# Input projection: the rotary matmul and the prompt key transpose are issued one block later

A Trainium2 kernel in raw Bass, reviewed for correctness before it was run.

## The reference

~~~python
import jax
import jax.numpy as jnp
from jax import lax
import numpy as np
D_MODEL = 1024
BATCH = 1
SEQ = 128
DEPTH = 2
DEC_BATCH = 1
DEC_SEQ = 512
PAST_LEN = 128
GRID_W = 64
EPS = 1e-6
ADA_CHUNKS = 6
GLA_W = D_MODEL // 4
GLA_DK = 64
GLA_DV = 64
GLA_HEADS = GLA_W // GLA_DV
GLA_RANK = 16
GLA_NORMALIZER = 16.0
GLA_CHUNK = 64
CONV_W = D_MODEL // 4
CONV_GROUPS = 4
CONV_K = 31
HEAD_DIM = 64
ATT_W = D_MODEL // 2
ATT_HEADS = ATT_W // HEAD_DIM
ATT_KV_HEADS = 2
ATT_GROUP = ATT_HEADS // ATT_KV_HEADS
Q_BLOCK = 128
ROPE_THETA = 10000.0
MIX_W = GLA_W + CONV_W + ATT_W
IN_SIZES = (GLA_HEADS * GLA_DK, GLA_HEADS * GLA_DK, GLA_W, GLA_W, GLA_RANK, GLA_RANK,
            CONV_W, CONV_W, ATT_W, ATT_KV_HEADS * HEAD_DIM, ATT_KV_HEADS * HEAD_DIM)
IN_COLS = sum(IN_SIZES)
PEER_HEADS = 8
PEER_NKEYS = 128
PEER_EXPERTS = PEER_NKEYS * PEER_NKEYS
PEER_DKEY = 128
PEER_TOPK = 16
TOKEN_BLOCK = 128
kernel_name = 'hymba_gla_conformer_gqa_peer_diffusion_step'
def rms_norm(x, g):
    xf = x.astype(jnp.float32)
    y = xf * lax.rsqrt(jnp.mean(xf * xf, axis=-1, keepdims=True) + EPS)
    return (y * g.astype(jnp.float32)).astype(x.dtype)
def group_layer_norm(u, g, b):
    bsz, t, ch = u.shape
    uf = u.astype(jnp.float32).reshape(bsz, t, CONV_GROUPS, ch // CONV_GROUPS)
    d = uf - jnp.mean(uf, axis=-1, keepdims=True)
    y = (d * lax.rsqrt(jnp.mean(d * d, axis=-1, keepdims=True) + EPS)).reshape(bsz, t, ch)
    return (y * g.astype(jnp.float32) + b.astype(jnp.float32)).astype(u.dtype)
def rope_axis(x, pos):
    m = x.shape[-1] // 2
    freqs = ROPE_THETA ** (-jnp.arange(m, dtype=jnp.float32) / m)
    ang = pos.astype(jnp.float32)[:, None] * freqs[None, :]
    cos = jnp.cos(ang)[None, :, None, :]
    sin = jnp.sin(ang)[None, :, None, :]
    xf = x.astype(jnp.float32)
    x1, x2 = xf[..., :m], xf[..., m:]
    return jnp.concatenate([x1 * cos - x2 * sin, x1 * sin + x2 * cos], axis=-1).astype(x.dtype)
def rope_2d(x):
    t = x.shape[1]
    rows = t // GRID_W
    pos = jnp.arange(rows * GRID_W)
    half = x.shape[-1] // 2
    return jnp.concatenate([rope_axis(x[..., :half], pos // GRID_W),
                            rope_axis(x[..., half:], pos % GRID_W)], axis=-1)
def attend(q, k, v):
    bsz, t = q.shape[:2]
    nb = t // Q_BLOCK
    qb = q.reshape(bsz, nb, Q_BLOCK, ATT_KV_HEADS, ATT_GROUP, HEAD_DIM).transpose(1, 0, 2, 3, 4, 5)
    def block(qi):
        s = jnp.einsum('bqkgd,bskd->bkgqs', qi, k).astype(jnp.float32)
        p = jax.nn.softmax(s, axis=-1).astype(v.dtype)
        return jnp.einsum('bkgqs,bskd->bqkgd', p, v)
    o = lax.map(block, qb)
    return o.transpose(1, 0, 2, 3, 4, 5).reshape(bsz, t, ATT_W)
def gla_chunk_scan(q, k, v, log_a, s0):
    bsz, t, nh, _ = q.shape
    n = t // GLA_CHUNK
    def chunks(z):
        return z.astype(jnp.float32).reshape(bsz, n, GLA_CHUNK, nh, z.shape[-1]).transpose(1, 0, 3, 2, 4)
    qc, kc, vc = chunks(q), chunks(k), chunks(v)
    bc = jnp.cumsum(chunks(log_a), axis=-2)
    lower = jnp.tril(jnp.ones((GLA_CHUNK, GLA_CHUNK), dtype=bool))
    def step(state, inp):
        qi, ki, vi, bi = inp
        q_dec = qi * jnp.exp(bi)
        k_dec = ki * jnp.exp(-bi)
        a = jnp.where(lower, jnp.einsum('bhid,bhjd->bhij', q_dec, k_dec), 0.0)
        o = jnp.einsum('bhij,bhje->bhie', a, vi) + jnp.einsum('bhid,bhde->bhie', q_dec, state)
        b_last = bi[:, :, -1, :]
        state = state * jnp.exp(b_last)[..., None] + jnp.einsum(
            'bhjd,bhje->bhde', ki * jnp.exp(b_last[:, :, None, :] - bi), vi)
        return state, o
    state, o = lax.scan(step, s0.astype(jnp.float32), (qc, kc, vc, bc))
    o = o.transpose(1, 0, 3, 2, 4).reshape(bsz, t, nh, v.shape[-1])
    return o.astype(q.dtype), state
def dwconv(u, w, b):
    ch = u.shape[-1]
    y = lax.conv_general_dilated(u, w[:, None, :].astype(u.dtype), (1,), [(CONV_K // 2, CONV_K // 2)],
                                 dimension_numbers=('NWC', 'WIO', 'NWC'), feature_group_count=ch)
    return y + b
def peer(h, wq, sub_keys, peer_u, peer_v):
    bsz, t, d = h.shape
    flat = h.reshape(-1, TOKEN_BLOCK, d)
    def block(xb):
        n = xb.shape[0]
        qry = (xb @ wq).reshape(n, PEER_HEADS, 2, PEER_DKEY // 2)
        s1 = jnp.einsum('nhd,hkd->nhk', qry[:, :, 0], sub_keys[:, 0]).astype(jnp.float32)
        s2 = jnp.einsum('nhd,hkd->nhk', qry[:, :, 1], sub_keys[:, 1]).astype(jnp.float32)
        v1, i1 = lax.top_k(s1, PEER_TOPK)
        v2, i2 = lax.top_k(s2, PEER_TOPK)
        cand = (v1[..., :, None] + v2[..., None, :]).reshape(n, PEER_HEADS, PEER_TOPK * PEER_TOPK)
        cidx = (i1[..., :, None] * PEER_NKEYS + i2[..., None, :]).reshape(n, PEER_HEADS, PEER_TOPK * PEER_TOPK)
        sc, pos = lax.top_k(cand, PEER_TOPK)
        idx = jnp.take_along_axis(cidx, pos, axis=-1)
        g = jax.nn.softmax(sc, axis=-1)
        act = jax.nn.gelu(jnp.einsum('nd,nhkd->nhk', xb, peer_u[idx]).astype(jnp.float32), approximate=False)
        w = (g * act).astype(xb.dtype)
        return jnp.einsum('nhk,nhkd->nd', w, peer_v[idx])
    return lax.map(block, flat).reshape(bsz, t, d)
def trunk_layer(x, cvec, p, l, ctx):
    bsz, t, _ = x.shape
    m = jax.nn.silu(cvec) @ p['ada_w'][l] + p['ada_b'][l]
    m = m.reshape(m.shape[:-1] + (1, ADA_CHUNKS, D_MODEL))
    shift1, scale1, gate1, shift2, scale2, gate2 = [m[..., i, :] for i in range(ADA_CHUNKS)]
    h = rms_norm(x, p['norm1_g'][l]) * (1 + scale1) + shift1
    proj = h @ p['w_in'][l]
    gq, gk, gv, gg, gaf, gab, cval, cgate, aq, ak, av = jnp.split(
        proj, np.cumsum(IN_SIZES)[:-1].tolist(), axis=-1)
    def heads(z, dh):
        return z.reshape(bsz, t, -1, dh)
    la_f = jax.nn.log_sigmoid((gaf @ p['gla_a_w_f'][l] + p['gla_a_b_f'][l]).astype(jnp.float32)) / GLA_NORMALIZER
    la_b = jax.nn.log_sigmoid((gab @ p['gla_a_w_b'][l] + p['gla_a_b_b'][l]).astype(jnp.float32)) / GLA_NORMALIZER
    qg = heads(gq, GLA_DK) * (GLA_DK ** -0.5)
    kg = heads(gk, GLA_DK)
    vg = heads(gv, GLA_DV)
    if ctx is None:
        s0_f = jnp.zeros((bsz, GLA_HEADS, GLA_DK, GLA_DV), jnp.float32)
        s0_b = s0_f
    else:
        s0_f, s0_b = ctx[2], ctx[3]
    o_f, s_f = gla_chunk_scan(qg, kg, vg, heads(la_f, GLA_DK), s0_f)
    o_b, s_b = gla_chunk_scan(jnp.flip(qg, 1), jnp.flip(kg, 1), jnp.flip(vg, 1),
                              jnp.flip(heads(la_b, GLA_DK), 1), s0_b)
    o_gla = rms_norm(o_f + jnp.flip(o_b, 1), p['gla_norm_g'][l]) * jax.nn.silu(heads(gg, GLA_DV))
    o_gla = o_gla.reshape(bsz, t, GLA_W)
    u = cval * jax.nn.sigmoid(cgate)
    u = dwconv(u, p['conv_w'][l], p['conv_b'][l])
    u = jax.nn.silu(group_layer_norm(u, p['conv_norm_g'][l], p['conv_norm_b'][l]))
    qa = rms_norm(heads(aq, HEAD_DIM), p['q_norm_g'][l])
    ka = rms_norm(heads(ak, HEAD_DIM), p['k_norm_g'][l])
    va = heads(av, HEAD_DIM)
    if ctx is None:
        keys, vals = ka, va
    else:
        qa = rope_2d(qa)
        keys = jnp.concatenate([ctx[0], rope_2d(ka)], axis=1)
        vals = jnp.concatenate([ctx[1], va], axis=1)
    qa = (qa * (HEAD_DIM ** -0.5)).reshape(bsz, t, ATT_KV_HEADS, ATT_GROUP, HEAD_DIM)
    o_att = attend(qa, keys, vals)
    mix = jnp.concatenate([o_gla, u, o_att], axis=-1) @ p['w_out'][l]
    x = x + gate1 * mix
    h2 = rms_norm(x, p['norm2_g'][l]) * (1 + scale2) + shift2
    x = x + gate2 * peer(h2, p['peer_wq'][l], p['peer_keys'][l], p['peer_u'][l], p['peer_v'][l])
    return x, ka, va, s_f.astype(x.dtype), s_b.astype(x.dtype)
def setup_inputs(seed: int = 0) -> dict:
    key = jax.random.key(seed)
    ks = jax.random.split(key, 32)
    def nrm(k, shape, s):
        return jax.random.normal(k, shape, jnp.float32) * s
    def gain(k, shape):
        return 1.0 + 0.02 * jax.random.normal(k, shape, jnp.float32)
    return {
        'x_prompt': nrm(ks[0], (BATCH, SEQ, D_MODEL), 1.0),
        'x_sample': nrm(ks[1], (DEC_BATCH, DEC_SEQ, D_MODEL), 1.0),
        'c': nrm(ks[2], (DEC_BATCH, D_MODEL), 1.0),
        'cache_k': nrm(ks[3], (DEC_BATCH, DEPTH, PAST_LEN, ATT_KV_HEADS, HEAD_DIM), 1.0),
        'cache_v': nrm(ks[4], (DEC_BATCH, DEPTH, PAST_LEN, ATT_KV_HEADS, HEAD_DIM), 1.0),
        'state_gla': nrm(ks[5], (DEC_BATCH, DEPTH, 2, GLA_HEADS, GLA_DK, GLA_DV), 1.0),
        'c_ctx': nrm(ks[6], (D_MODEL,), 1.0),
        'ada_w': nrm(ks[7], (DEPTH, D_MODEL, ADA_CHUNKS * D_MODEL), 0.5 * D_MODEL ** -0.5),
        'ada_b': nrm(ks[8], (DEPTH, ADA_CHUNKS * D_MODEL), 0.02),
        'norm1_g': gain(ks[9], (DEPTH, D_MODEL)),
        'norm2_g': gain(ks[10], (DEPTH, D_MODEL)),
        'w_in': nrm(ks[11], (DEPTH, D_MODEL, IN_COLS), D_MODEL ** -0.5),
        'gla_a_w_f': nrm(ks[12], (DEPTH, GLA_RANK, GLA_HEADS * GLA_DK), GLA_RANK ** -0.5),
        'gla_a_b_f': nrm(ks[13], (DEPTH, GLA_HEADS * GLA_DK), 0.02),
        'gla_a_w_b': nrm(ks[14], (DEPTH, GLA_RANK, GLA_HEADS * GLA_DK), GLA_RANK ** -0.5),
        'gla_a_b_b': nrm(ks[15], (DEPTH, GLA_HEADS * GLA_DK), 0.02),
        'gla_norm_g': gain(ks[16], (DEPTH, GLA_HEADS, GLA_DV)),
        'conv_w': nrm(ks[17], (DEPTH, CONV_K, CONV_W), CONV_K ** -0.5),
        'conv_b': nrm(ks[18], (DEPTH, CONV_W), 0.02),
        'conv_norm_g': gain(ks[19], (DEPTH, CONV_W)),
        'conv_norm_b': nrm(ks[20], (DEPTH, CONV_W), 0.02),
        'q_norm_g': gain(ks[21], (DEPTH, HEAD_DIM)),
        'k_norm_g': gain(ks[22], (DEPTH, HEAD_DIM)),
        'w_out': nrm(ks[23], (DEPTH, MIX_W, D_MODEL), MIX_W ** -0.5),
        'peer_wq': nrm(ks[24], (DEPTH, D_MODEL, PEER_HEADS * PEER_DKEY), D_MODEL ** -0.5),
        'peer_keys': nrm(ks[25], (DEPTH, PEER_HEADS, 2, PEER_NKEYS, PEER_DKEY // 2), (PEER_DKEY // 2) ** -0.5),
        'peer_u': nrm(ks[26], (DEPTH, PEER_EXPERTS, D_MODEL), D_MODEL ** -0.5),
        'peer_v': nrm(ks[27], (DEPTH, PEER_EXPERTS, D_MODEL), 0.5),
    }
def reference(x_prompt, x_sample, c, cache_k, cache_v, state_gla, c_ctx, ada_w, ada_b, norm1_g, norm2_g,
              w_in, gla_a_w_f, gla_a_b_f, gla_a_w_b, gla_a_b_b, gla_norm_g, conv_w, conv_b,
              conv_norm_g, conv_norm_b, q_norm_g, k_norm_g, w_out, peer_wq, peer_keys, peer_u, peer_v):
    p = {'ada_w': ada_w, 'ada_b': ada_b, 'norm1_g': norm1_g, 'norm2_g': norm2_g, 'w_in': w_in,
         'gla_a_w_f': gla_a_w_f, 'gla_a_b_f': gla_a_b_f, 'gla_a_w_b': gla_a_w_b, 'gla_a_b_b': gla_a_b_b,
         'gla_norm_g': gla_norm_g, 'conv_w': conv_w, 'conv_b': conv_b, 'conv_norm_g': conv_norm_g,
         'conv_norm_b': conv_norm_b, 'q_norm_g': q_norm_g, 'k_norm_g': k_norm_g, 'w_out': w_out,
         'peer_wq': peer_wq, 'peer_keys': peer_keys, 'peer_u': peer_u, 'peer_v': peer_v}
    x = x_prompt
    ks_, vs_, sts_ = [], [], []
    for l in range(DEPTH):
        x, k_l, v_l, sf_l, sb_l = trunk_layer(x, c_ctx, p, l, None)
        ks_.append(k_l)
        vs_.append(v_l)
        sts_.append(jnp.stack([sf_l, sb_l], axis=1))
    y_prompt = x
    new_cache_k = jnp.stack(ks_, axis=1)
    new_cache_v = jnp.stack(vs_, axis=1)
    new_state_gla = jnp.stack(sts_, axis=1)
    x = x_sample
    for l in range(DEPTH):
        ctx = (cache_k[:, l], cache_v[:, l], state_gla[:, l, 0], state_gla[:, l, 1])
        x, _, _, _, _ = trunk_layer(x, c, p, l, ctx)
    y_sample = x
    return (y_prompt, y_sample, new_cache_k, new_cache_v, new_state_gla)
_drawn_inputs = setup_inputs
def setup_inputs(seed=0):
    import zlib
    import numpy as np
    out = dict(_drawn_inputs(seed))
    spreads = {}
    factors = {'cache_k': 4.191,
     'cache_v': 3.635,
     'state_gla': 7.217,
     'norm2_g': 3.152,
     'gla_a_b_f': 8.0,
     'gla_a_b_b': 7.613,
     'gla_norm_g': 7.266,
     'conv_b': 5.72,
     'conv_norm_g': 7.351,
     'conv_norm_b': 7.608,
     'q_norm_g': 8.0,
     'k_norm_g': 3.31}
    for name, (base, spread) in spreads.items():
        noise = np.random.default_rng([zlib.crc32(name.encode()), seed]).standard_normal(out[name].shape)
        drawn = base * np.exp(spread * noise) if base else spread * noise
        out[name] = jnp.asarray(drawn.astype(out[name].dtype))
    for name, factor in factors.items():
        out[name] = (out[name] * factor).astype(out[name].dtype)
    return out
~~~

## The kernel before

This version passed the check below.

Parts that the change does not touch are left out, as marked.

~~~python
import numpy as np
import concourse.bass as bass
from concourse import mybir
from contextlib import ExitStack
F32 = mybir.dt.float32
U32 = mybir.dt.uint32
BF16 = mybir.dt.bfloat16
ALU = mybir.AluOpType
ACT = mybir.ActivationFunctionType
AX = mybir.AxisListType
P = 128
D = 1024
KT = D // P
DEPTH = 2
N_SAMPLE, N_PROMPT = 512, 128
NTOK = N_SAMPLE + N_PROMPT
NT = NTOK // P
NT_S = N_SAMPLE // P
CHUNK = 64
NCH = NTOK // CHUNK
TAPS = 31
PAD = TAPS // 2
EPS = 1e-6
NCOLS = 2336
GQ0, GK0, GV0, GG0, GA0, CV0, CG0, AQ0, AK0, AV0 = 0, 256, 512, 768, 1024, 1056, 1312, 1568, 2080, 2208
HEADS, TOPK, NKEYS = 8, 16, 128
EXPERTS = NKEYS * NKEYS
WRING = 3
RING = 8
DIAGS = 4
LIVE = 4
T = 40
C_ID, C_MEAN, C_ROT, C_DUP, C_MASK, C_COS, C_SIN, C_SCAN, C_IOTA, C_ONE, C_EYE2 = (
    0, 128, 256, 384, 640, 896, 1408, 1920, 2560, 2576, 2578)
C_END = 2642
HALF = P // 2
R_CB, R_CNG, R_CNB, R_GLG, R_ABF, R_ABB, R_QG, R_KG, R_END = 62, 64, 66, 68, 70, 72, 74, 75, 76
def group_of(t):
    return 0 if t < NT_S else 1
def build(nc, x_prompt, x_sample, c, cache_k, cache_v, state_gla, c_ctx, ada_w, ada_b, norm1_g, norm2_g,
# ... lines 41 to 44 left out
    with ctx:
        def sb(name, shape, dt=F32):
            return ctx.enter_context(nc.sbuf_tensor(name, shape, dt))
        def sem(name):
            return ctx.enter_context(nc.semaphore(name))
        CST = sb("constants", [P, C_END])
        X = sb("residual", [P, NT, D])
# ... lines 52 to 93 left out
        A = sb("arena", [P, 37680])
# ... lines 95 to 104 left out
        HT = at3(6144, KT, NTOK)
# ... lines 106 to 108 left out
        SQ = at(19456, NTOK)
        SD = at(20096, NTOK)
        RT = at(20736, N_SAMPLE)
        CK = at(21248, P)
        KC = at(21376, P)
        CV = at3(21504, 2, NTOK)
        CG = at3(22784, 2, NTOK)
        AQ = at3(24064, 4, NTOK)
        AK = at(26624, NTOK)
        GA = A[0:32, 27264:27904]
        GK = at3(27904, 2, NTOK)
        GQ = at3(29184, 2, NTOK)
        GG = at3(30464, 2, NTOK)
        UPW = N_SAMPLE + N_PROMPT + 4 * PAD
        UP = at3(31744, 2, UPW)
        VT = at3(33144, NT, 384)
        vec_rows = A[0:R_END, 24064:24192]
        CX = at3(11264, 2, NTOK)
        CVAL = at(12544, P)
        KOUT = at(12672, P)
        MIX = at3(6144, KT, NTOK)
        KTD = at3(16512, 2, 768)
        PR = at3(18432, 2, NTOK)
        PRT = at3(19712, 2, NTOK)
        OTOK = at(20992, 512)
        LZ = at3(21504, 4, NTOK)
        ST = [A[:, i:i + 1408].rearrange("p (s e) -> p s e", s=11) for i in (16384, 17792, 19200, 27904)]
        LA = at3(0, 4, NTOK)
        KK = LZ
        QD = at3(12800, 4, NTOK)
        KD = [at(i, NTOK) for i in (26624, 27264, 31744, 32384)]
        KKT = A[:, 35064:37624].rearrange("p (i t f) -> p i t f", i=4, t=NT)
        ATM = A[:, 25472:26496].rearrange("p (r h d i) -> p r h d i", r=2, h=2, d=2)
        OG = at3(21504, 2, NTOK)
        OSQ = at3(22784, 2, NTOK)
        OSD = at3(24064, 2, NTOK)
        CSQ = at3(2560, 2, NTOK)
        WOUT = [at3(0, 4, D), at3(12288, 4, D)]
        TMP = at(34168, D)
        gain2 = at(35192, D)
        xsq = at(11264, D)
        UR = at3(0, RING, D)
        VR = at3(8192, RING, D)
        WQ = at3(16384, KT, D)
        H2 = at3(26624, 2, D)
        H2T = at3(28672, KT, P)
        KRAW = at3(32000, HEADS, P)
        QT = at(29824, P)
        SCC = at3(29952, 2, NKEYS)
        SC2 = at3(30208, 2, NKEYS)
        CAND = at(30464, 256)
        CAND2 = at(30720, 256)
        OH = at(30976, 512)
        DG = at3(31488, DIAGS, HALF)
        KEYS = at3(24576, HEADS, 256)
        PS = ctx.enter_context(nc.psum_tensor("ps", [P, 8, 512], F32))
        PSF = PS[:, :, :].rearrange("p b n -> p (b n)")
# ... lines 166 to 169 left out
        S = {n: sem(n) for n in (
# ... lines 171 to 204 left out
        PH = 3
# ... lines 206 to 208 left out
        BLOCKS = ([(CG[:, 0, :], P, CG0), (CV[:, 0, :], P, CV0), (CG[:, 1, :], P, CG0 + P), (CV[:, 1, :], P, CV0 + P)]
# ... lines 210 to 214 left out
        NB = len(BLOCKS)
        WIDE = 4
        CHUNKS = [(0, 512 * n) for n in range(WIDE, 12)] + [(1, 512 * n) for n in range(12)]
        NC = len(CHUNKS)
        COLS = range(8, 8 + WIDE)
        FIRST_MOD = 3
# ... lines 221 to 224 left out
        IN_PROJECT = NB - FIRST_MOD
# ... lines 226 to 228 left out
        DECAY_AT, EXP_AT, PRODUCT_AT = (12, 16, 23, 30), (16, 20, 27, 34), (20, 27, 34, 38)
# ... lines 230 to 234 left out
        scratch = nc.dram_tensor("modulation_rows", (DEPTH, 2, 6 * D), F32, kind="Internal").ap()
        UNITS = [(AK, R_KG)] + [(AQ[:, j, :], R_QG) for j in range(4)]
        NU = len(UNITS)
        STEPS = [(t, h) for t in range(NT) for h in range(8)]
        NS = len(STEPS)
# ... lines 240 to 254 left out
        UPD = updates()
        NUPD = len(UPD)
        EARLY_TAPS = 18
        VBANK = (4, 5, 6)
        SEGS = ((0, N_SAMPLE, 0), (N_SAMPLE, N_PROMPT, N_SAMPLE + 2 * PAD))
        N_OUT = 10
        GROUPS = range(2)
# ... lines 262 to 436 left out
                    pool.indirect_dma_start(UR[:, k % RING, :], None, u_rows,
                                            bass.IndirectOffsetOnAxis(ap=rows[:, g % LIVE, k:k + 1], axis=0))\
                        .then_inc(u_in[k % RING], 16)
                def gather_v(g, k):
                    n = T * l + g
                    if n * TOPK + k >= RING:
                        pool.wait_ge(S["v_free"], n * TOPK + k + 1 - RING)
                    pool.indirect_dma_start(VR[:, k % RING, :], None, v_rows,
                                            bass.IndirectOffsetOnAxis(ap=rows[:, g % LIVE, k:k + 1], axis=0))\
                        .then_inc(v_in[k % RING], 16)
                for k in range(TOPK):
                    gather_u(0, k)
                for g in range(T):
                    for k in range(TOPK):
                        if g + 1 < T:
                            gather_u(g + 1, k)
                        gather_v(g, k)
                phase_end(pool, PH * l + 3)
        @block.tensor
        def _(pe):
            def mm(out, lhsT, rhs, start=True, stop=True):
                return pe.matmul(out, lhsT, rhs, start=start, stop=stop)
            def wide(out, lhsT, rhs, start=True, stop=True):
                mm(out[:, 0:512], lhsT, rhs[:, 0:512], start, stop)
                return mm(out[:, 512:NTOK], lhsT, rhs[:, 512:NTOK], start, stop)
            def keep_busy(bank, n):
                for _ in range(n):
                    mm(PS[:, bank, :], ident, cos_t)
            def start():
                pe.wait_ge(S["const_in"], 16)
                for t in range(2):
                    h_transposes(0, t)
                pe.wait_ge(S["cond_ready"], 2)
                pe.wait_ge(S["adab_in"], 16)
                for n in range(WIDE):
                    pe.wait_ge(wide_in[n], 16)
                    for k in range(KT):
                        for j in range(4):
                            mm(PS[32 * j:32 * j + 32, 4 + n, 0:P], cond_s[:, k, :], wide_slab[n][:, k, P * j:P * j + P],
                               k == 0, False)
                    for j in range(4):
                        m = mm(PS[32 * j:32 * j + 2, 4 + n, 0:P], CST[0:1, C_ONE:C_ONE + 2],
                               ada_bias[:, 512 * n + P * j:512 * n + P * j + P], False, True)
                    m.then_inc(S["m_ps"], 1)
                for n in range(WIDE):
                    pe.wait_ge(S["m_row_done"], n + 1)
                    turn_rows(m_first[:, n, :], 4 + n)
            def turn_rows(rows_of, bank):
                m = mm(PS[:, bank, 256:264].rearrange("p (j g) -> p j g", j=4), rows_of,
                       ident.rearrange("p (j c) -> p j c", j=4)[:, :, 0:2])
                m.then_inc(S["mc_ps"], 1)
            def mod_chunk(bank, n):
                pe.wait_ge(slab_in, 64 * (n + 1))
                pe.wait_ge(S["m_row_done"], WIDE + n)
                if n - 1 in COLS:
                    turn_rows(m_chunk, bank)
                    pe.wait_ge(S["mc_done"], n - COLS[0])
                for k in range(KT):
                    for j in range(4):
                        mm(PS[32 * j:32 * j + 32, bank, 0:P], cond_s[:, k, :],
                           ada_slab[j // 2][:, k, P * (j % 2):P * (j % 2) + P], k == 0, False)
                for j in range(4):
                    m = mm(PS[32 * j:32 * j + 2, bank, 0:P], CST[0:1, C_ONE:C_ONE + 2],
                           ada_slab[j // 2][0:1, KT, P * (j % 2):P * (j % 2) + P], False, True)
                m.then_inc(S["m_ps"], 1)
            def h_transposes(l, t):
                pe.wait_ge(S["h_ready"], NT * l + t + 1)
                if t >= 2:
                    pe.wait_ge(S["ht_act"], NT * l + t - 1)
                    pe.wait_ge(S["ht_dve"], NT * l + t - 1)
                for k in range(KT):
                    m = pe.transpose(pair(t % 2)[:, P * k:P * k + P], hbuf[:, t % 2, P * k:P * k + P], ident)
                m.then_inc(S["ht_ps"], 1)
            def project(l):
                pe.wait_ge(S["vec_in"], 16 * 12 * (l + 1))
                if l == 0:
                    pe.wait_ge(S["mc_ready"], 1)
                pe.transpose(PS[:, 4, 0:R_END], vec_rows, CST[0:R_END, C_ID:C_ID + R_END]).then_inc(S["vec_ps"], 1)
                pe.wait_ge(S["ck_in"], 16 * (l + 1))
                pe.transpose(PS[:, 5, 0:P], CK, ident).then_inc(S["kc_ps"], 1)
                for t in range(0 if l else 2, NT):
                    h_transposes(l, t)
                pe.wait_ge(S["ht_act"], NT * l + NT)
                pe.wait_ge(S["ht_dve"], NT * l + NT)
                pe.wait_ge(S["vec_ready"], l + 1)
                pe.wait_ge(S["kc_ready"], l + 1)
                def variance(u):
                    pe.wait_ge(S["sq_ready"], NU * l + u + 1)
                    if u:
                        pe.wait_ge(S["sd_ready"], NU * l + u)
                    wide(pair(0), mean_mat, SQ).then_inc(S["var_ps"], 1)
                def rotated(u):
                    pe.wait_ge(S["n_ready"], NU * l + u + 1)
                    if u:
                        pe.wait_ge(S["rope_done"], NU * l + u)
                    mm(PS[:, 2, :], rot_mat, UNITS[u][0][:, 0:N_SAMPLE]).then_inc(S["rot_ps"], 1)
                for b, (_, w, _c) in enumerate(BLOCKS):
                    pe.wait_ge(win_in[b % WRING], 16 * (len(range(b % WRING, NB, WRING)) * l + b // WRING + 1))
                    if b >= 2:
                        pe.wait_ge(S["proj_ev"], NB * l + b - 1)
                    for k in range(KT):
                        m = wide(pair(2 + b % 2)[0:w], win[b % WRING][:, k, 0:w], HT[:, k, :], k == 0, k == KT - 1)
                    m.then_inc(S["proj_ps"], 1)
                    if 0 <= b - 5 < NU:
                        variance(b - 5)
                    if 0 <= b - 7 < NU:
                        rotated(b - 7)
                    if 11 <= b < 15:
                        i = b - 11
                        if i == 0:
                            pe.wait_ge(S["misc_in"], 48 * (l + 1))
                            pe.wait_ge(S["sd_ready"], NU * (l + 1))
                            pe.wait_ge(S["proj_ev"], NB * l + 10)
                        else:
                            pe.wait_ge(S["z_ready"], 4 * l + i)
                        wide(pair(0), gla_w[:, i // 2, P * (i % 2):P * (i % 2) + P], GA).then_inc(S["z_ps"], 1)
                    if b == 13:
                        pe.wait_ge(S["rope_done"], NU * (l + 1))
                        pe.transpose(PS[:, 2, 0:P], AK[:, N_SAMPLE:NTOK], ident).then_inc(S["kout_ps"], 1)
                    if l == 0 and in_project(b) is not None:
                        mod_chunk(3, in_project(b))
            def attention(l):
                def scores(i):
                    t, h = STEPS[i]
                    if i >= 2:
                        pe.wait_ge(S["p_ready"], NS * l + i - 1)
                    q = slice(64 * (h % 2), 64 * (h % 2) + 64)
                    k0, nk = keys_of(t)
                    for a in range(0, nk, 512):
                        b = min(nk, a + 512)
                        m = mm(pair(i % 2)[:, a:b], AQ[q, h // 2, P * t:P * t + P], KTD[q, h // 4, k0 + a:k0 + b])
                    m.then_inc(S["s_ps"], 1)
                def evacuated(i):
                    pe.wait_ge(S["pt_dve" if i % 2 else "pt_act"], NS // 2 * l + i // 2 + 1)
                def transposes(i):
                    pe.wait_ge(S["p_ready"], NS * l + i + 1)
                    if i >= 1:
                        evacuated(i - 1)
                    for s in range(keys_of(STEPS[i][0])[1] // P):
                        m = pe.transpose(pair(2)[:, P * s:P * s + P], PR[:, i % 2, P * s:P * s + P], ident)
                    m.then_inc(S["pt_ps"], 1)
                def values(i):
                    t, h = STEPS[i]
                    evacuated(i)
                    if h == 0 and t:
                        pe.wait_ge(S["o_ready"], NT * l + t)
                    v = vals_of(t)
                    for s, vt in enumerate(v):
                        m = mm(PS[:, 6, 64 * h:64 * h + 64], PRT[:, i % 2, P * s:P * s + P],
                               vt[:, 64 * (h // 4):64 * (h // 4) + 64], s == 0, s == len(v) - 1)
                    m.then_inc(S["o_ps"], 1)
                def out_transposes(t):
                    pe.wait_ge(S["o_ready"], NT * l + t + 1)
                    if l == 0:
                        pe.wait_ge(S["m_row_done"], WIDE + min(NC, IN_PROJECT + (8 * t + 9) // 3 + 1))
                    if t:
                        pe.wait_ge(S["ot_ready"], NT * l + t)
                    for j in range(4):
                        m = pe.transpose(PS[:, 7, P * j:P * j + P], OTOK[:, P * j:P * j + P], ident)
                    m.then_inc(S["ot_ps"], 1)
                pe.wait_ge(S["rope_done"], NU * (l + 1))
                pe.wait_ge(S["z_ready"], 4 * (l + 1))
                pe.wait_ge(S["kout_ready"], l + 1)
                if l == 0:
                    pe.wait_ge(S["m_row_done"], WIDE + IN_PROJECT)
                for kv in range(2):
                    dup = CST[:, C_DUP + P * kv:C_DUP + P * kv + P]
                    o = pair(kv)
                    mm(o[:, 0:512], dup, AK[:, 0:512])
                    mm(o[:, 512:640], dup, KC)
                    mm(o[:, 640:768], dup, AK[:, N_SAMPLE:NTOK]).then_inc(S["dup_ps"], 1)
                def values_projection(t):
                    if t >= 3:
                        pe.wait_ge(S["vt_ready"], NT * l + t - 2)
                    for k in range(KT):
                        m = mm(PS[:, VBANK[t % 3], 0:384], HT[:, k, P * t:P * t + P], w_v[:, k, :], k == 0, k == KT - 1)
                    m.then_inc(S["vt_ps"], 1)
                pe.wait_ge(S["wv_in"], 32 * (l + 1))
                pe.wait_ge(S["proj_ev"], NB * (l + 1))
                for t in range(NT - 2):
                    values_projection(t)
                pe.wait_ge(S["dup_ready"], 2 * (l + 1))
                pe.wait_ge(S["misc_in"], 48 * (l + 1))
                for i in range(NS + 4):
                    if i == 11:
                        if l == 0:
                            pe.wait_ge(S["m_row_done"], WIDE + IN_PROJECT + 3)
                        keep_busy(7, 4)
                    if i < NS:
                        scores(i)
                    if i < 2:
                        values_projection(NT - 2 + i)
                    if i == 2:
                        pe.wait_ge(S["vt_ready"], NT * (l + 1))
                    if 2 <= i < NS + 2:
                        transposes(i - 2)
                    if l == 0 and in_attention(i) is not None:
                        if i >= 12:
                            pe.wait_ge(S["ot_ready"], (i - 12) // 8 + 1)
                        mod_chunk(7, in_attention(i))
                    if 3 <= i < NS + 3:
                        values(i - 3)
                    if i >= 11 and i % 8 == 3:
                        out_transposes((i - 11) // 8)
            def gla_out(l, s):
                hp, t = s // NT, s % NT
                pe.wait_ge(S["atm_ready"], 2 * NT * l + s + 1)
                o = pair(hp)
                for n, (dr, ch) in enumerate(((0, 2 * t), (0, 2 * t + 1), (1, 2 * t), (1, 2 * t + 1))):
                    i = 2 * dr + hp
                    cols = slice(64 * ch, 64 * ch + 64)
                    mm(o[:, cols], ST[i][:, ch, :], QD[:, i, cols], n == 0, False)
                for hb in range(2):
                    head = 2 * hp + hb
                    for dr in range(2):
                        m = mm(o[64 * hb:64 * hb + 64, P * t:P * t + P], VT[:, t, 64 * head:64 * head + 64],
                               ATM[:, s % 2, hb, dr, :], False, dr == 1)
                m.then_inc(S["og_ps"], 1)
            def gla(l):
                def kk_transposes(i):
                    for t in range(NT):
                        m = pe.transpose(zp(i)[:, P * t:P * t + P], KK[:, i, P * t:P * t + P], ident)
# ... lines 659 to 764 left out
                        if g + 3 < T:
                            if k == 0:
                                query(l, g + 3)
                            if k == 6:
                                key_scores(l, g + 3)
                        pe.wait_ge(v_in[k % RING], n * 32 + 16 * (k // RING + 1))
                        pe.wait_ge(v_in[k % RING + 1], n * 32 + 16 * (k // RING + 1))
                        pe.wait_ge(S["diag_ready"], n * TOPK + k + 2)
                        for cc in range(2):
                            c = slice(512 * cc, 512 * cc + 512)
                            for turn in range(2):
                                for src in (slice(0, HALF), slice(HALF, P)):
                                    dst = slice(HALF, P) if (src.start == 0) == (turn == 1) else slice(0, HALF)
                                    m = mm(PS[dst, 4 * turn + cc, :], DG[src, (k + turn) % DIAGS, :],
                                           VR[src, (k + turn) % RING, c], h == 0 and k == 0,
                                           turn == 1 and h == HEADS - 1 and k == TOPK - 2)
                                if cc:
                                    m.then_inc(S["v_free"], 1)
                    if h == HEADS - 1:
                        pe.wait_ge(S["turned_out"], NT * l + t + 1)
                        for cc in range(2):
                            for dst in (slice(0, HALF), slice(HALF, P)):
                                m = mm(PS[dst, cc, :], ident[:, HALF - dst.start:P - dst.start],
                                       TMP[:, 512 * cc:512 * cc + 512], False, True)
                        m.then_inc(S["acc_ps"], 1)
            start()
            for l in range(DEPTH):
                project(l)
                attention(l)
                phase_end(pe, PH * l + 1)
                gla(l)
                phase_end(pe, PH * l + 2)
                out_project(l)
                peer(l)
                phase_end(pe, PH * l + 3)
        @block.scalar
        def _(act):
            st = Steps(act, "act")
            def start():
                act.wait_ge(S["cond_in"], 32)
                act.wait_ge(S["cond_zero"], 1)
                for group in GROUPS:
                    act.activation(cond_s[:, :, group], cond[:, group, :], ACT.Silu).then_inc(S["cond_ready"], 1)
                act.wait_ge(S["x_in"], 32)
            def mod_rows(bank, n):
                if n - 1 in COLS:
                    c = n - 1 - COLS[0]
                    act.wait_ge(S["mc_ps"], WIDE + c + 1)
                    act.activation(mod_col[:, 1, 4 * c:4 * c + 4, :],
                                   PS[:, bank, 256:264].rearrange("p (j g) -> p j g", j=4), ACT.Copy)\
                        .then_inc(S["mc_done"], 1)
                act.wait_ge(S["m_ps"], WIDE + n + 1)
                act.wait_ge(S["mod_out"], 64 * stored(n))
                act.activation(m_chunk, PS[:, bank, 0:P], ACT.Copy).then_inc(S["m_row_done"], 1)
            def project(l):
                for t in range(NT):
                    st.link(act.activation(hbuf[:, t % 2, :], X[:, t, :], ACT.Square, accum_out=sumsq[:, 0, t:t + 1]))
                act.sem_inc(S["ss_done"], 1)
                act.wait_ge(S["ms_done"], l + 1)
                act.activation(rms[:, 0:NT], rstd[:, 0:NT], ACT.Sqrt).then_inc(S["sd_done"], 1)
                def h_out(t):
                    act.wait_ge(S["mc_ready"], l + 1)
                    act.wait_ge(S["ht_ps"], NT * l + t + 1)
                    for k in range(KT // 2):
                        c = mod_col[:, l, :, group_of(t)]
                        m = act.activation(HT[:, k, P * t:P * t + P], pair(t % 2)[:, P * k:P * k + P], ACT.Identity,
                                           bias=c[:, k:k + 1], scale=c[:, KT + k:KT + k + 1])
                    m.then_inc(S["ht_act"], 1)
                def vectors_out():
                    act.wait_ge(S["vec_ps"], l + 1)
                    act.activation(vec[:, :], PS[:, 4, 0:R_END], ACT.Copy).then_inc(S["vec_ready"], 1)
                    act.wait_ge(S["kc_ps"], l + 1)
                    act.activation(KC, PS[:, 5, 0:P], ACT.Copy).then_inc(S["kc_ready"], 1)
                if l:
                    vectors_out()
                for t in range(2):
                    h_out(t)
                if l == 0:
                    vectors_out()
                for t in range(2, NT):
                    h_out(t)
                def square(u):
                    if u:
                        act.wait_ge(S["var_ps"], NU * l + u)
                    act.wait_ge(S["proj_ev"], NB * l + 4 + u + 1)
                    act.activation(SQ, UNITS[u][0], ACT.Square).then_inc(S["sq_ready"], 1)
                def deviation(u):
                    act.wait_ge(S["var_ps"], NU * l + u + 1)
                    if u:
                        act.wait_ge(S["n_ready"], NU * l + u)
                    act.activation(SD, pair(0)[:, 0:NTOK], ACT.Sqrt, bias=eps_c[:, 0:1]).then_inc(S["sd_ready"], 1)
                for b, (dst, w, _c) in enumerate(BLOCKS):
                    act.wait_ge(S["proj_ps"], NB * l + b + 1)
                    f = ACT.Sigmoid if b in (0, 2) else ACT.Silu if b >= NB - 2 else ACT.Copy
                    act.activation(dst, pair(2 + b % 2)[0:w, 0:NTOK], f).then_inc(S["proj_ev"], 1)
                    if 0 <= b - 6 < NU:
                        deviation(b - 6)
                    if 0 <= b - 4 < NU:
                        square(b - 4)
                    if b >= 12:
                        i = b - 12
                        col = (R_ABF if i < 2 else R_ABB) + i % 2
                        act.wait_ge(S["z_ps"], 4 * l + i + 1)
                        act.activation(LA[:, i, :], pair(0)[:, 0:NTOK], ACT.Identity, bias=vec[:, col:col + 1])\
                            .then_inc(S["z_ready"], 1)
                    if b == 14:
                        act.wait_ge(S["kout_ps"], l + 1)
                        act.activation(KOUT, PS[:, 2, 0:P], ACT.Copy).then_inc(S["kout_ready"], 1)
                    if l == 0 and in_project(b) is not None:
                        mod_rows(3, in_project(b))
            def attention(l):
                def softmax(i):
                    t, h = STEPS[i]
                    act.wait_ge(S["nmax_ready"], NS * l + i + 1)
                    if i >= 2:
                        act.wait_ge(S["pt_ps"], NS * l + i - 1)
                    if h == 0 and t >= 2:
                        act.wait_ge(S["o_ready"], NT * l + t - 1)
                    nk = keys_of(t)[1]
                    act.activation(PR[:, i % 2, 0:nk], pair(i % 2)[:, 0:nk], ACT.Exp, bias=nmax[:, i % 4:i % 4 + 1],
                                   scale=0.125, accum_out=psum_p[:, t % 2, h:h + 1]).then_inc(S["p_ready"], 1)
                def evacuate(i):
                    act.wait_ge(S["pt_ps"], NS * l + i + 1)
                    if i >= 2:
                        act.wait_ge(S["o_ps"], NS * l + i - 1)
                    nk = keys_of(STEPS[i][0])[1]
                    act.activation(PRT[:, i % 2, 0:nk], pair(2)[:, 0:nk], ACT.Copy).then_inc(S["pt_act"], 1)
                def out_evacuate(t):
                    act.wait_ge(S["ot_ps"], NT * l + t + 1)
                    act.activation(MIX[:, 4:8, P * t:P * t + P], PS[:, 7, :].rearrange("p (j n) -> p j n", j=4),
                                   ACT.Copy).then_inc(S["ot_ready"], 1)
                for kv in range(2):
                    act.wait_ge(S["dup_ps"], 2 * l + kv + 1)
                    act.activation(KTD[:, kv, :], pair(kv)[:, 0:768], ACT.Copy).then_inc(S["dup_ready"], 1)
                def values_out(t):
                    act.wait_ge(S["vt_ps"], NT * l + t + 1)
                    act.activation(VT[:, t, :], PS[:, VBANK[t % 3], 0:384], ACT.Copy).then_inc(S["vt_ready"], 1)
                for t in range(NT - 2):
                    values_out(t)
                act.wait_ge(S["z_ready"], 4 * (l + 1))
                for i in range(NS + 5):
                    if i == 2:
                        act.wait_ge(S["conv_done"], 2 * (l + 1))
                    if 2 <= i < 6:
                        st.link(act.activation(LZ[:, i - 2, :], LA[:, i - 2, :], ACT.Abs))
                    if 6 <= i < 10:
                        st.link(act.activation(LZ[:, i - 6, :], LZ[:, i - 6, :], ACT.Exp, scale=-1.0))
                    if i == 10:
                        act.activation(LZ[:, :, :], LZ[:, :, :], ACT.Ln, bias=1.0).then_inc(S["ln_done"], 1)
                    if part_at(i, EXP_AT, 3):
                        j, part = part_at(i, EXP_AT, 3)
                        if part == 0:
                            act.wait_ge(S["b_ready"], 4 * l + j + 1)
                            act.activation(QD[:, j, :], LA[:, j, :], ACT.Exp, scale=1 / 16)
                        elif part == 1:
                            act.activation(KD[j], LA[:, j, :], ACT.Exp, scale=-1 / 16)
                        else:
                            act.activation(KK[:, j, :], KK[:, j, :], ACT.Exp, scale=1 / 16).then_inc(S["ex_done"], 1)
                    if i == EXP_AT[3] + 3:
                        act.activation(e_last[:, :, :], e_last[:, :, :], ACT.Exp, scale=1 / 16)                            .then_inc(S["el_ready"], 1)
                    if i < NS:
                        softmax(i)
                    if i < 2:
                        values_out(NT - 2 + i)
                    if 2 <= i < NS + 2 and i % 2 == 0:
                        evacuate(i - 2)
                    if i >= 12 and i % 8 == 4:
                        out_evacuate((i - 12) // 8)
                    if l == 0 and in_attention(i) is not None:
                        mod_rows(7, in_attention(i))
            def gla(l):
                def keys_out(i):
                    act.wait_ge(S["kk_ps"], 4 * l + i + 1)
                    act.activation(KKT[:, i, :, :], zp(i)[:, 0:NTOK].rearrange("p (t f) -> p t f", t=NT), ACT.Copy)\
                        .then_inc(S["kk_ready"], 1)
                act.wait_ge(S["mod_out"], 64 * stored(NC))
                for i in range(2):
                    keys_out(i)
                for ct in range(2):
                    act.wait_ge(S["cx_cent"], 2 * l + ct + 1)
                    act.activation(CSQ[:, ct, :], CX[:, ct, :], ACT.Square).then_inc(S["cx_sq"], 1)
                for i in range(2, 4):
                    keys_out(i)
                for ct in range(2):
                    act.wait_ge(S["cx_var"], 2 * l + ct + 1)
                    act.activation(CSQ[:, ct, :], zp(ct)[:, 0:NTOK], ACT.Sqrt, bias=eps_c[:, 0:1])\
                        .then_inc(S["cx_sd"], 1)
                for ct in range(2):
                    act.wait_ge(S["cx_ready"], 2 * l + ct + 1)
                    act.activation(MIX[:, 2 + ct, :], CX[:, ct, :], ACT.Silu, bias=vec[:, R_CNB + ct:R_CNB + ct + 1])
                for hp in range(2):
                    act.wait_ge(S["og_ps"], 2 * NT * l + NT * (hp + 1))
                    act.activation(OG[:, hp, :], pair(hp)[:, 0:NTOK], ACT.Copy)
                    act.activation(OSQ[:, hp, :], pair(hp)[:, 0:NTOK], ACT.Square).then_inc(S["og_sq"], 1)
                for hp in range(2):
                    act.wait_ge(S["og_var"], 2 * l + hp + 1)
                    st.link(act.activation(OSD[:, hp, :], pair(hp)[:, 0:NTOK], ACT.Ln, bias=eps_c[:, 0:1]))
                    act.activation(OSD[:, hp, :], OSD[:, hp, :], ACT.Exp, scale=-0.5).then_inc(S["og_sd"], 1)
            def query_out(l, g):
                n = T * l + g
                act.wait_ge(S["q_ps"], n + 1)
                if n:
                    act.wait_ge(S["sc_ps"], n)
                act.activation(QT, PS[:, 6, 0:P], ACT.Copy).then_inc(S["q_ready"], 1)
            def scores_out(l, g):
                n = T * l + g
                act.wait_ge(S["sc_ps"], n + 1)
                if n:
                    act.wait_ge(S["sc_taken"], n)
                act.activation(SCC[:, :, :].rearrange("p a b -> p (a b)"), PS[:, 6, 128:384], ACT.Copy)\
                    .then_inc(S["sc_now"], 1)
# ... lines 976 to 1060 left out
        def _(dve):
# ... lines 1062 to 1069 left out
            def project(l):
# ... lines 1071 to 1122 left out
                for u, (src, g) in enumerate(UNITS):
                    dve.wait_ge(S["sd_ready"], NU * l + u + 1)
                    st.link(dve.reciprocal(SD, SD))
                    stt(src, src, vec[:, g:g + 1], SD, ALU.mult, ALU.mult).then_inc(S["n_ready"], 1)
                    dve.wait_ge(S["rot_ps"], NU * l + u + 1)
                    s5 = src[:, 0:N_SAMPLE]
                    st.do(tt(RT, PS[:, 2, :], sin_t, ALU.mult))
                    st.link(tt(s5, s5, cos_t, ALU.mult))
                    tt(s5, s5, RT, ALU.add).then_inc(S["rope_done"], 1)
                    dve.wait_ge(S["rope_done"], NU * l + u + 1)
                convolve(EARLY_TAPS, TAPS)
                dve.drain().then_inc(S["conv_done"], 1)
# ... lines 1135 to 1378 left out
_INS = ['x_prompt', 'x_sample', 'c', 'cache_k', 'cache_v', 'state_gla', 'c_ctx', 'ada_w', 'ada_b', 'norm1_g',
        'norm2_g', 'w_in', 'gla_a_w_f', 'gla_a_b_f', 'gla_a_w_b', 'gla_a_b_b', 'gla_norm_g', 'conv_w', 'conv_b',
        'conv_norm_g', 'conv_norm_b', 'q_norm_g', 'k_norm_g', 'w_out', 'peer_wq', 'peer_keys', 'peer_u', 'peer_v']
_OUTS = [(1, 128, 1024), (1, 512, 1024), (1, 2, 128, 2, 64), (1, 2, 128, 2, 64), (1, 2, 2, 4, 64, 64)]
def kernel(**inputs):
# ... lines 1384 to 1389 left out
    for name in _INS:
        a = _np.ascontiguousarray(inputs[name])
        arrays[f"in_{name}"] = a
        args.append(nc.dram_tensor(f"in_{name}", a.shape, _mybir.dt.from_np(a.dtype), kind="ExternalInput").ap())
    arrays["in_consts"] = shape_constants()
    args.append(nc.dram_tensor("in_consts", (P, C_END), F32, kind="ExternalInput").ap())
    for i, shape in enumerate(_OUTS):
        args.append(nc.dram_tensor(f"out_{i}", shape, F32, kind="ExternalOutput").ap())
# ... lines 1398 to 1401 left out
~~~

## The change

In the projection phase, the q/k units are normalised and rotated while TensorE continues with later column blocks. The change issues each unit's rotation matmul one block later, so that VectorE has a further block's time to produce the normalised unit before TensorE needs it. The transpose of the prompt keys and its ScalarE copy also move one block later, because they must follow the last rotation.

~~~diff
--- before.py
+++ after.py
@@ -538,10 +538,10 @@
                         m = wide(pair(2 + b % 2)[0:w], win[b % WRING][:, k, 0:w], HT[:, k, :], k == 0, k == KT - 1)
                     m.then_inc(S["proj_ps"], 1)
                     if 0 <= b - 5 < NU:
                         variance(b - 5)
-                    if 0 <= b - 7 < NU:
-                        rotated(b - 7)
+                    if 0 <= b - 8 < NU:
+                        rotated(b - 8)
                     if 11 <= b < 15:
                         i = b - 11
                         if i == 0:
                             pe.wait_ge(S["misc_in"], 48 * (l + 1))
@@ -549,9 +549,9 @@
                             pe.wait_ge(S["proj_ev"], NB * l + 10)
                         else:
                             pe.wait_ge(S["z_ready"], 4 * l + i)
                         wide(pair(0), gla_w[:, i // 2, P * (i % 2):P * (i % 2) + P], GA).then_inc(S["z_ps"], 1)
-                    if b == 13:
+                    if b == 14:
                         pe.wait_ge(S["rope_done"], NU * (l + 1))
                         pe.transpose(PS[:, 2, 0:P], AK[:, N_SAMPLE:NTOK], ident).then_inc(S["kout_ps"], 1)
                     if l == 0 and in_project(b) is not None:
                         mod_chunk(3, in_project(b))
@@ -866,9 +866,9 @@
                         col = (R_ABF if i < 2 else R_ABB) + i % 2
                         act.wait_ge(S["z_ps"], 4 * l + i + 1)
                         act.activation(LA[:, i, :], pair(0)[:, 0:NTOK], ACT.Identity, bias=vec[:, col:col + 1])\
                             .then_inc(S["z_ready"], 1)
-                    if b == 14:
+                    if b == 15:
                         act.wait_ge(S["kout_ps"], l + 1)
                         act.activation(KOUT, PS[:, 2, 0:P], ACT.Copy).then_inc(S["kout_ready"], 1)
                     if l == 0 and in_project(b) is not None:
                         mod_rows(3, in_project(b))
~~~

## The check

The check is the build for the chip, then a run in the instruction-level simulator with its race detector on. The run must end, and the outputs must be finite and agree with the reference within bounds. The ways it can end:

A. it passes
B. a data race: two accesses to the same memory (SBUF, PSUM or DRAM) that nothing orders, a PSUM bank conflict among them
C. a semaphore race: a wait that different increments can meet, or an increment or clear that is not ordered with a wait and can change what the wait sees
D. deadlock or hang: instructions wait on each other for ever, whether the build finds the cycle, the simulator stops, or the run times out
E. NaN or inf turns up in an output or on the way
F. wrong values: finite, but they differ from the reference by more than the check allows
G. a read of memory that was never written or still holds another tile's data, or an access out of bounds
H. the build refuses the kernel: no space, an operand or instruction that the hardware rules do not allow, or a check of the builder such as low-precision accumulation
I. the chip stops the program with an error

## The review, before the run

The order of waits across TensorE, ScalarE and VectorE carries the most risk, since the edit moves work within TensorE's in-order stream.

**Numbering.** `UNITS` has five entries (AK and four AQ). `square(u)` waits for `proj_ev` at `4 + u + 1`, so unit u is block 4+u. The GA wait `NB * l + 10` makes GA block 9. With two blocks each of GK, GQ and GG, NB is 16.

**Stations per unit after the change.**
- TensorE runs `variance(u)` at b = u+5 and `rotated(u)` at b = u+8. Within one block, `variance` comes first.
- ScalarE runs `square(u)` at b = u+4 and `deviation(u)` at b = u+6.
- VectorE handles units strictly in order. It waits on `sd_ready`, increments `n_ready`, waits on `rot_ps`, then increments `rope_done`.

**Back-pressure waits.** SQ, SD and banks 0 and 1 are single-buffered, so each stage holds the next unit:
- `variance(u)` waits for `sd_ready` ≥ u.
- `deviation(u)` waits for `n_ready` ≥ u, because it overwrites SD.
- Unit u's `stt` on VectorE comes after unit u-1's `dve.wait_ge(S["rot_ps"], NU * l + u + 1)`.

**TensorE at b = 8, l = 0.**
1. The block's matmuls run and `proj_ps` reaches 9. Then `variance(3)` is called. Its `sq_ready` ≥ 4 comes from `square(3)` at ScalarE b = 7 and is met. It then needs `sd_ready` ≥ 3, which is `deviation(2)`.
2. `deviation(2)` runs at ScalarE b = 8. `var_ps` ≥ 3 is met, because `variance(2)` ran at b = 7. It then needs `n_ready` ≥ 2, which is unit 1's `stt` on VectorE.
3. VectorE has done unit 0's `stt`, so `n_ready` is 1. It now stands at unit 0's wait for `rot_ps` ≥ 1.
4. The first `rot_ps` increment comes from `rotated(0)`. The new condition `0 <= b - 8 < NU` places it at b = 8, after `variance(3)` in TensorE's stream.

TensorE therefore waits for ScalarE, ScalarE for VectorE, and VectorE for a matmul behind TensorE's own wait. No data or timing breaks this cycle.

**The old order.** `rotated(0)` stood at b = 7, after `variance(2)`. That needs `sd_ready` ≥ 2, so `deviation(1)`, so `n_ready` ≥ 1, which is unit 0's `stt` and comes before any `rot_ps` wait. VectorE was released before `variance(3)`. The old distance of two blocks from `variance` to `rotated` was the largest this issue order allows. The new distance is three.

**Other effects of the edit.**
- Bank 2: `rotated` still waits on `rope_done` before overwriting it. The key transpose at b = 14 waits for `rope_done` = NU(l+1), and `rotated(4)` is at b = 12. This is sound in itself.
- KOUT: ScalarE's copy at b = 15 follows the transpose at TensorE b = 14. `kout_ps` and `kout_ready` still get one increment per layer, and b = 15 exists. `attention` still waits for `kout_ready` before reusing banks 2 and 3.
- Bank 3: modulation chunks keep their own bank and their own order. At b = 8, `mod_chunk` stands behind the blocked call.
- Gate matmuls: `z` at b = 11 waits for `sd_ready` = NU and reuses banks 0 and 1 after `deviation(4)`. This adds no race.
- Semaphore totals per layer are unchanged, so the fault lies in order and not in count.
- Shapes, dtypes, operands and numerics are untouched, so the build rules and values give no new concern.
- Up to b = 7 the only difference is the missing `rotated(0)`, which adds no unordered access that could be reported earlier.

The place that deserves least trust is `rotated(b - 8)`, placed after `variance(b - 5)`.

Chances: A 2%, B 1%, C 1%, D 94%, E 0.5%, F 0.5%, G 0.5%, H 0.3%, I 0.2%.

Forecast: D

## The result

The version deadlocked.

~~~text
DeadlockException: Deadlock detected!
simulate(): machine quiescent with 21 timeline(s) still parked — deadlock:
  core 0 I-11668: parked on DeviceAcquire { device: Engine { engine: PE, component: WAIT_STAGE }, role: OTHER, parts: DeviceParts { mask: 65535, mode: 0 } }
  core 0 I-11668: parked on SemWait { wait: SyncWait { sync_type: semaphore, id: 140, ant_name: Some("sd_ready"), wait_mode: sem_ge_imm, wait_value: Some(3), wait_reg: None }, receive_overhead_ns: 29 }
  core 0 I-11669: parked on DeviceAcquire { device: Engine { engine: PE, component: WAIT_STAGE }, role: OTHER, parts: DeviceParts { mask: 65535, mode: 0 } }
  core 0 I-11671: parked on DeviceAcquire { device: Engine { engine: PE, component: WAIT_STAGE }, role: OTHER, parts: DeviceParts { mask: 65535, mode: 0 } }
  core 0 I-11673: parked on DeviceAcquire { device: Engine { engine: PE, component: WAIT_STAGE }, role: OTHER, parts: DeviceParts { mask: 65535, mode: 0 } }
  core 0 I-161: parked on SemWait { wait: SyncWait { sync_type: semaphore, id: 117, ant_name: Some("m_ps"), wait_mode: sem_ge_imm, wait_value: Some(10), wait_reg: None }, receive_overhead_ns: 0 }
  core 0 I-23199: parked on SemWait { wait: SyncWait { sync_type: semaphore, id: 141, ant_name: Some("n_ready"), wait_mode: sem_ge_imm, wait_value: Some(2), wait_reg: None }, receive_overhead_ns: 8 }
  core 0 I-23201: parked on DeviceAcquire { device: Engine { engine: Activation, component: WAIT_STAGE }, role: OTHER, parts: DeviceParts { mask: 65535, mode: 0 } }
  core 0 I-27760: parked on SemWait { wait: SyncWait { sync_type: semaphore, id: 142, ant_name: Some("rot_ps"), wait_mode: sem_ge_imm, wait_value: Some(1), wait_reg: None }, receive_overhead_ns: 7 }
  core 0 I-27761: parked on DeviceAcquire { device: Engine { engine: DVE, component: WAIT_STAGE }, role: OTHER, parts: DeviceParts { mask: 65535, mode: 0 } }
  core 0 I-27763: parked on DeviceAcquire { device: Engine { engine: DVE, component: WAIT_STAGE }, role: OTHER, parts: DeviceParts { mask: 65535, mode: 0 } }
  core 0 I-27765: parked on DeviceAcquire { device: Engine { engine: DVE, component: WAIT_STAGE }, role: OTHER, parts: DeviceParts { mask: 65535, mode: 0 } }
  core 0 I-595: parked on SemWait { wait: SyncWait { sync_type: semaphore, id: 213, ant_name: Some("phase"), wait_mode: sem_ge_imm, wait_value: Some(4), wait_reg: None }, receive_overhead_ns: 8 }
  Core 0: PE waits for ACT, ACT waits for DVE, DVE waits for PE.
[cut]
~~~

## The repair

A later version passed the same check. Against the failing version:

~~~diff
--- before.py
+++ after.py
@@ -533,30 +533,30 @@
                 for b, (_, w, _c) in enumerate(BLOCKS):
                     pe.wait_ge(win_in[b % WRING], 16 * (len(range(b % WRING, NB, WRING)) * l + b // WRING + 1))
                     if b >= 2:
                         pe.wait_ge(S["proj_ev"], NB * l + b - 1)
                     for k in range(KT):
                         m = wide(pair(2 + b % 2)[0:w], win[b % WRING][:, k, 0:w], HT[:, k, :], k == 0, k == KT - 1)
                     m.then_inc(S["proj_ps"], 1)
                     if 0 <= b - 5 < NU:
                         variance(b - 5)
-                    if 0 <= b - 8 < NU:
-                        rotated(b - 8)
+                    if 0 <= b - 7 < NU:
+                        rotated(b - 7)
                     if 11 <= b < 15:
                         i = b - 11
                         if i == 0:
                             pe.wait_ge(S["misc_in"], 48 * (l + 1))
                             pe.wait_ge(S["sd_ready"], NU * (l + 1))
                             pe.wait_ge(S["proj_ev"], NB * l + 10)
                         else:
                             pe.wait_ge(S["z_ready"], 4 * l + i)
                         wide(pair(0), gla_w[:, i // 2, P * (i % 2):P * (i % 2) + P], GA).then_inc(S["z_ps"], 1)
-                    if b == 14:
+                    if b == 13:
                         pe.wait_ge(S["rope_done"], NU * (l + 1))
                         pe.transpose(PS[:, 2, 0:P], AK[:, N_SAMPLE:NTOK], ident).then_inc(S["kout_ps"], 1)
                     if l == 0 and in_project(b) is not None:
                         mod_chunk(3, in_project(b))
             def attention(l):
                 def scores(i):
                     t, h = STEPS[i]
                     if i >= 2:
                         pe.wait_ge(S["p_ready"], NS * l + i - 1)
@@ -848,32 +848,32 @@
                         act.wait_ge(S["var_ps"], NU * l + u)
                     act.wait_ge(S["proj_ev"], NB * l + 4 + u + 1)
                     act.activation(SQ, UNITS[u][0], ACT.Square).then_inc(S["sq_ready"], 1)
                 def deviation(u):
                     act.wait_ge(S["var_ps"], NU * l + u + 1)
                     if u:
                         act.wait_ge(S["n_ready"], NU * l + u)
                     act.activation(SD, pair(0)[:, 0:NTOK], ACT.Sqrt, bias=eps_c[:, 0:1]).then_inc(S["sd_ready"], 1)
                 for b, (dst, w, _c) in enumerate(BLOCKS):
-                    act.wait_ge(S["proj_ps"], NB * l + b + 1)
-                    f = ACT.Sigmoid if b in (0, 2) else ACT.Silu if b >= NB - 2 else ACT.Copy
-                    act.activation(dst, pair(2 + b % 2)[0:w, 0:NTOK], f).then_inc(S["proj_ev"], 1)
                     if 0 <= b - 6 < NU:
                         deviation(b - 6)
-                    if 0 <= b - 4 < NU:
-                        square(b - 4)
                     if b >= 12:
                         i = b - 12
                         col = (R_ABF if i < 2 else R_ABB) + i % 2
                         act.wait_ge(S["z_ps"], 4 * l + i + 1)
                         act.activation(LA[:, i, :], pair(0)[:, 0:NTOK], ACT.Identity, bias=vec[:, col:col + 1])\
                             .then_inc(S["z_ready"], 1)
-                    if b == 15:
+                    act.wait_ge(S["proj_ps"], NB * l + b + 1)
+                    f = ACT.Sigmoid if b in (0, 2) else ACT.Silu if b >= NB - 2 else ACT.Copy
+                    act.activation(dst, pair(2 + b % 2)[0:w, 0:NTOK], f).then_inc(S["proj_ev"], 1)
+                    if 0 <= b - 4 < NU:
+                        square(b - 4)
+                    if b == 14:
                         act.wait_ge(S["kout_ps"], l + 1)
                         act.activation(KOUT, PS[:, 2, 0:P], ACT.Copy).then_inc(S["kout_ready"], 1)
                     if l == 0 and in_project(b) is not None:
                         mod_rows(3, in_project(b))
             def attention(l):
                 def softmax(i):
                     t, h = STEPS[i]
                     act.wait_ge(S["nmax_ready"], NS * l + i + 1)
                     if i >= 2:
~~~

## Which parts matter

Each of these was run through the same check:

- only the part of the repair at lines 542 to 543 (from `if 0 <= b - 8 < NU:`) of the failing version: passed the check
- only the part of the repair at lines 553 to 553 (from `if b == 14:`) of the failing version: deadlocked, as before
- only the part of the repair at lines 857 to 863 (from `act.wait_ge(S["proj_ps"], NB * l + b + 1)`) of the failing version: deadlocked, as before
- only the part of the repair at lines 870 to 870 (from `if b == 15:`) of the failing version: failed with a data race ("RaceCondition: Single-core race (core 0) / WRITE(arena) without proper synchronization with prior op WRITE(arena) which is Activation instruction #31, but this WRITE is only synchronized with Activation instructions through #30. / Prior Instruction I-23149 : ACT Activation wait:S[proj_ps]>=1 out=[dt.float32@arena_set+22784:[[37680, 128], [1, 640]]] in=[dt.float32@ps_set+2048:[[4096, 128], [1, 640]], 0, 1, 0] func=ActivationFunctionType.Sigmoid  update:S[proj_ev]++1")

## Why

The fault is the pair of lines `if 0 <= b - 8 < NU:` and `rotated(b - 8)`. They place the first rotation behind a wait that needs that rotation.

**Code order of waiters and holders, layer 0**
- **TensorE, trip b = 8.** After the block's matmuls, `variance(b - 5)` is `variance(3)`. It waits `pe.wait_ge(S["sd_ready"], NU * l + u)`, which is `sd_ready` ≥ 3. `rotated(0)`, the first increment of `rot_ps`, stands after it in the same trip.
- **ScalarE, trip b = 8.** The third increment of `sd_ready` comes from `deviation(2)`. Before its Sqrt it waits `act.wait_ge(S["n_ready"], NU * l + u)`, which is `n_ready` ≥ 2, because it overwrites the single SD buffer.
- **VectorE.** The second increment of `n_ready` is unit 1's `stt`. Unit 0's `dve.wait_ge(S["rot_ps"], NU * l + u + 1)`, which is `rot_ps` ≥ 1, stands before it in the loop over `UNITS`.

So TensorE waits for ScalarE, ScalarE for VectorE, and VectorE for a matmul that TensorE has not reached. The message shows the same three values: `sd_ready` at 3 on PE, `n_ready` at 2 and `rot_ps` at 1. It closes with "PE waits for ACT, ACT waits for DVE, DVE waits for PE."

The waits on `m_ps` and `phase` are not needed to close this cycle. TensorE increments `m_ps` in `start` and in `mod_chunk`, and the `mod_chunk` of trip b = 8 cannot be reached past the parked wait.

**Why the older spacing worked**
With `rotated(b - 7)`, `rotated(0)` is issued at b = 7 after `variance(2)`. That call needs `sd_ready` ≥ 2, hence `deviation(1)`, hence `n_ready` ≥ 1. Unit 0's `stt` gives that before VectorE meets any `rot_ps` wait. VectorE is released before `variance(3)` is reached.

**What the repair's parts do**
- **Lines 542 to 543** (back to `b - 7`) passed alone. They are a cure: they move the producer of `rot_ps` ahead of the wait that depends on it, and remove no wait.
- **Line 553** (transpose back to b = 13) deadlocked alone. The cycle closes at b = 8, before that line acts.
- **Lines 857 to 863** deadlocked alone. By its line numbers this part deletes ScalarE's evacuation and `square` calls, which the repair puts back only just ahead of line 870. With that `proj_ev` increment gone, TensorE would already stop at b = 2 in `pe.wait_ge(S["proj_ev"], NB * l + b - 1)`, so this run says nothing about the `rot_ps` cycle. Its message is not printed.
- **Line 870** did not pass alone and ended in a data race. By its place in the diff, this part holds the KOUT copy back at b = 14 and also the re-added evacuation and `square` calls, while the old ones at lines 857 to 863 stay, so each block is evacuated twice.

Since lines 542 to 543 passed with the transpose at b = 14 and the KOUT copy at b = 15, those two moves are harmless.

**What stays open**
The race in the line 870 run fits a block that is evacuated twice. Its earlier write is the one that waits `S[proj_ps]>=1`, at arena offset 22784, which is block 0's Sigmoid into `CG[:, 0, :]`. The later write is not named, but the re-added copy of that Sigmoid would write the same bytes with no wait between the two that covers the first (the re-added wait is on `proj_ps`, which TensorE raises), at block 0 and so before the cycle can close at b = 8. That run does not show the cycle gone, since `rotated(b - 8)` is still there.

Calling `rotated(b - 8)` before `variance(b - 5)` in the same trip should also break this cycle, because at b = 8 it needs only `n_ready` ≥ 1 (not run).

## On a chip

Yes, by the code's order a chip would hang too, because the three engines wait on semaphores that only one another can raise. The Trainium skill's page "Debugging Trainium Hangs" lists unsatisfiable semaphore waits as a cause of kernel hangs, and its page "TensorE: Matmul & The Clock Gate" says matmuls stay in program order, so `rotated(0)` could not overtake the blocked `variance(3)`. No run on a chip is shown.

## The review in hindsight

The review forecast the deadlock and named the cycle that the tool printed, with the same three values: `sd_ready` ≥ 3, `n_ready` ≥ 2 and `rot_ps` ≥ 1. The deciding step was "VectorE has done unit 0's `stt`, so `n_ready` is 1. It now stands at unit 0's wait for `rot_ps` ≥ 1." That placed VectorE inside its own loop instead of treating `n_ready` as a free counter.

It then noted that `rotated(0)` comes "after `variance(3)` in TensorE's stream". Comparing with the old order showed why a distance of two blocks had worked and three did not.

The review also called the moved key transpose and KOUT copy sound. The run of lines 542 to 543 alone supports this: it passed with both of those moves still in place. No step in the review is contradicted by the runs.

## What to carry to other kernels

When work is delayed in one engine's in-order stream, write out every wait it now stands behind, and follow each through the other engines to see whether it needs the delayed increment. Single-buffered stages with back-pressure, like SD here, limit how far a consumer can trail its producer: two blocks passed and three deadlocked. Matching semaphore totals do not show this, because the counts here were unchanged and only the order was wrong.
